# Final-layer MoE epilogue: RMS statistics and scaling taken straight from the PSUM accumulators, with the overflow branch and output stores reworked to match

A Trainium2 kernel in Tile, reviewed for correctness before it was run.

## The reference

~~~python
import math
import jax
import jax.numpy as jnp
from jax import lax
import numpy as np
D_MODEL = 1024
BATCH = 1
SEQ = 256
DEPTH = 2
CTX_LEN = 256
GRID_W = 64
NORM_EPS = 1e-6
DA_QK_DIM = 64
DA_V_DIM = 2 * DA_QK_DIM
DA_WIDTH = D_MODEL // 2
DA_HEADS = DA_WIDTH // DA_V_DIM
DA_QK_COLS = DA_HEADS * 2 * DA_QK_DIM
DA_COLS = 2 * DA_QK_COLS + DA_WIDTH
DA_QBLOCK = 128
ROPE_THETA = 10000.0
RW_HEAD_DIM = 64
RW_WIDTH = D_MODEL // 4
RW_HEADS = RW_WIDTH // RW_HEAD_DIM
RW_DECAY_RANK = 32
RW_ICL_RANK = 32
RW_GATE_RANK = 64
RW_DECAY_SCALE = 0.606531
RW_GN_EPS = 64e-5
RW_COLS = 3 * RW_WIDTH + 2 * RW_DECAY_RANK + 2 * RW_ICL_RANK + RW_GATE_RANK
ML_HEAD_DIM = 64
ML_WIDTH = D_MODEL - DA_WIDTH - RW_WIDTH
ML_HEADS = ML_WIDTH // ML_HEAD_DIM
ML_CHUNK = 128
ML_COLS = 4 * ML_WIDTH + 4 * ML_HEADS
IN_COLS = DA_COLS + RW_COLS + ML_COLS
MIX_WIDTH = DA_WIDTH + RW_WIDTH + ML_WIDTH
N_GROUPS = 4
EXPERTS_PER_GROUP = 8
N_EXPERTS = N_GROUPS * EXPERTS_PER_GROUP
TOP_K = 2
EXPERT_HIDDEN = D_MODEL // 2
MOE_BLOCK = 256
kernel_name = 'hybrid_diffattn_rwkv7_mlstm_hmoe_dit'
def rms_norm(x, g):
    xf = x.astype(jnp.float32)
    y = xf * lax.rsqrt(jnp.mean(xf * xf, axis=-1, keepdims=True) + NORM_EPS)
    return (y * g.astype(jnp.float32)).astype(x.dtype)
def layer_norm_nogain(y, eps):
    mu = jnp.mean(y, axis=-1, keepdims=True)
    var = jnp.mean(jnp.square(y - mu), axis=-1, keepdims=True)
    return (y - mu) * lax.rsqrt(var + eps)
def split_heads(u, h, d):
    return u.reshape(u.shape[:-1] + (h, d))
def neighbour_mean(z):
    zp = jnp.pad(z, ((0, 0), (1, 1), (0, 0)))
    return 0.5 * (zp[:, :-2] + zp[:, 2:])
def dwconv3(z, w, b):
    zp = jnp.pad(z, ((0, 0), (1, 1), (0, 0)))
    return zp[:, :-2] * w[0] + zp[:, 1:-1] * w[1] + zp[:, 2:] * w[2] + b
def axial_rope(u, row, col):
    half = DA_QK_DIM // 2
    nf = half // 2
    inv = ROPE_THETA ** (-jnp.arange(nf, dtype=jnp.float32) / nf)
    def rot(v, pos):
        ang = pos[:, None] * inv
        cos = jnp.cos(ang)[None, :, None, None, :]
        sin = jnp.sin(ang)[None, :, None, None, :]
        v1, v2 = v[..., :nf], v[..., nf:]
        return jnp.concatenate([v1 * cos - v2 * sin, v1 * sin + v2 * cos], axis=-1)
    uf = u.astype(jnp.float32)
    return jnp.concatenate([rot(uf[..., :half], row), rot(uf[..., half:], col)], axis=-1).astype(u.dtype)
def diff_attention(q, k, v, lam):
    B, Tq = q.shape[:2]
    nb = Tq // DA_QBLOCK
    qb = jnp.moveaxis(q.reshape((B, nb, DA_QBLOCK) + q.shape[2:]), 1, 0)
    scale = DA_QK_DIM ** -0.5
    def block(qi):
        s = jnp.einsum('bqhmd,bkhmd->bhmqk', qi, k).astype(jnp.float32) * scale
        p = jax.nn.softmax(s, axis=-1)
        a = p[:, :, 0] - lam * p[:, :, 1]
        return jnp.einsum('bhqk,bkhe->bqhe', a, v.astype(jnp.float32))
    o = lax.map(block, qb)
    return jnp.moveaxis(o, 0, 1).reshape((B, Tq) + o.shape[3:])
def da_heads(z):
    B, T = z.shape[:2]
    q = z[..., :DA_QK_COLS].reshape(B, T, DA_HEADS, 2, DA_QK_DIM)
    k = z[..., DA_QK_COLS:2 * DA_QK_COLS].reshape(B, T, DA_HEADS, 2, DA_QK_DIM)
    v = z[..., 2 * DA_QK_COLS:DA_COLS].reshape(B, T, DA_HEADS, DA_V_DIM)
    return q, k, v
def da_post(o, g, lam_init):
    B, T = o.shape[:2]
    return (rms_norm(o, g) * (1.0 - lam_init)).reshape(B, T, DA_WIDTH)
def rwkv_step(S, inp):
    r, w, kk, a, k, v = inp
    sa = jnp.einsum('dbhij,dbhj->dbhi', S, kk)
    S = S * w[..., None, :] - sa[..., :, None] * (kk * a)[..., None, :] + v[..., :, None] * k[..., None, :]
    return S, jnp.einsum('dbhij,dbhj->dbhi', S, r)
def rwkv_group(z, state0, mu, w0, w2, a0, a2, g2, k_k, k_a, r_k, ln_g, ln_b):
    z = z.astype(jnp.float32)
    z = z + mu * (neighbour_mean(z) - z)
    B, T = z.shape[:2]
    C, H, N = RW_WIDTH, RW_HEADS, RW_HEAD_DIM
    r, k, v = z[..., :C], z[..., C:2 * C], z[..., 2 * C:3 * C]
    o1 = 3 * C + 2 * RW_DECAY_RANK
    o2 = o1 + 2 * RW_ICL_RANK
    wd = z[..., 3 * C:o1].reshape(B, T, 2, RW_DECAY_RANK)
    ad = z[..., o1:o2].reshape(B, T, 2, RW_ICL_RANK)
    gd = z[..., o2:]
    decay = jnp.exp(-RW_DECAY_SCALE * jax.nn.sigmoid(w0 + jnp.einsum('btdr,drc->btdc', jnp.tanh(wd), w2)))
    a = jax.nn.sigmoid(a0 + jnp.einsum('btdr,drc->btdc', ad, a2))
    g = jax.nn.sigmoid(gd) @ g2
    kk = split_heads(k * k_k, H, N)
    kk = kk / jnp.maximum(jnp.sqrt(jnp.sum(kk * kk, axis=-1, keepdims=True)), 1e-12)
    kmod = split_heads(k[:, :, None, :] * (1.0 + (a - 1.0) * k_a), H, N)
    rh = split_heads(r, H, N)
    vh = split_heads(v, H, N)
    def shared(u):
        return jnp.stack([u, jnp.flip(u, 1)], 0).transpose(2, 0, 1, 3, 4)
    def per_dir(u):
        return jnp.stack([u[:, :, 0], jnp.flip(u[:, :, 1], 1)], 0).transpose(2, 0, 1, 3, 4)
    state, ys = lax.scan(rwkv_step, state0,
                         (shared(rh), per_dir(split_heads(decay, H, N)), shared(kk),
                          per_dir(split_heads(a, H, N)), per_dir(kmod), shared(vh)))
    y = (ys[:, 0] + jnp.flip(ys[:, 1], 0)).transpose(1, 0, 2, 3)
    y = layer_norm_nogain(y, RW_GN_EPS).reshape(B, T, C) * ln_g + ln_b
    bonus = jnp.sum(rh * r_k * (kmod[:, :, 0] + kmod[:, :, 1]), axis=-1, keepdims=True) * vh
    return (y + bonus.reshape(B, T, C)) * g, state
def mlstm_chunk_step(carry, inp):
    C0, n0, m0 = carry
    q, k, v, ig, lf = inp
    L = q.shape[-2]
    mask = jnp.tril(jnp.ones((L, L), dtype=bool))
    b = jnp.cumsum(lf, axis=-1)
    dmat = jnp.where(mask, b[..., :, None] - b[..., None, :] + ig[..., None, :], -jnp.inf)
    inter = b + m0[..., None]
    m = jnp.maximum(jnp.max(dmat, axis=-1), inter)
    s = jnp.einsum('...td,...sd->...ts', q, k) * jnp.exp(dmat - m[..., None])
    ie = jnp.exp(inter - m)
    num = jnp.einsum('...ts,...sd->...td', s, v) + ie[..., None] * jnp.einsum('...td,...ed->...te', q, C0)
    den = jnp.sum(s, axis=-1) + ie * jnp.einsum('...td,...d->...t', q, n0)
    h = num / jnp.maximum(jnp.abs(den), jnp.exp(-m))[..., None]
    b_last = b[..., -1]
    gam = b_last[..., None] - b + ig
    m_new = jnp.maximum(b_last + m0, jnp.max(gam, axis=-1))
    sc = jnp.exp(gam - m_new[..., None])
    carry_decay = jnp.exp(b_last + m0 - m_new)
    C_new = carry_decay[..., None, None] * C0 + jnp.einsum('...s,...se,...sd->...ed', sc, v, k)
    n_new = carry_decay[..., None] * n0 + jnp.einsum('...s,...sd->...d', sc, k)
    return (C_new, n_new, m_new), h
def mlstm_group(z, state0, conv_w, conv_b, gate_b, norm_g):
    z = z.astype(jnp.float32)
    B, T = z.shape[:2]
    W, H, d, L = ML_WIDTH, ML_HEADS, ML_HEAD_DIM, ML_CHUNK
    nc = T // L
    qk = jax.nn.silu(dwconv3(z[..., :2 * W], conv_w, conv_b))
    q = split_heads(qk[..., :W], H, d)
    k = split_heads(qk[..., W:], H, d) * (d ** -0.5)
    v = split_heads(z[..., 2 * W:3 * W], H, d)
    o = z[..., 3 * W:4 * W]
    gates = (z[..., 4 * W:] + gate_b).reshape(B, T, 2, 2, H)
    ig = gates[:, :, :, 0]
    lf = jax.nn.log_sigmoid(gates[:, :, :, 1])
    def shared(u):
        u = jnp.stack([u, jnp.flip(u, 1)], 0)
        return u.reshape(2, B, nc, L, H, d).transpose(2, 0, 1, 4, 3, 5)
    def per_dir(u):
        u = jnp.stack([u[:, :, 0], jnp.flip(u[:, :, 1], 1)], 0)
        return u.reshape(2, B, nc, L, H).transpose(2, 0, 1, 4, 3)
    state, hs = lax.scan(mlstm_chunk_step, state0,
                         (shared(q), shared(k), shared(v), per_dir(ig), per_dir(lf)))
    hs = hs.transpose(1, 2, 0, 4, 3, 5).reshape(2, B, T, H, d)
    h = layer_norm_nogain(hs[0] + jnp.flip(hs[1], 1), NORM_EPS).reshape(B, T, W) * norm_g
    return jax.nn.sigmoid(o) * h, state
def hier_moe(h, wg, bg, we, be, w_gu, w_down):
    f32 = jnp.float32
    N, D = h.shape
    hf = h.astype(f32)
    g_logits = hf @ wg.astype(f32) + bg.astype(f32)
    g_prob = jax.nn.softmax(g_logits, axis=-1)
    g_sel = jnp.argmax(g_logits, axis=-1)
    g_w = jnp.take_along_axis(g_prob, g_sel[:, None], axis=-1)
    e_logits = (hf @ we.astype(f32) + be.astype(f32)).reshape(N, N_GROUPS, EXPERTS_PER_GROUP)
    e_logits = jnp.take_along_axis(e_logits, g_sel[:, None, None], axis=1)[:, 0]
    top_p, top_i = lax.top_k(jax.nn.softmax(e_logits, axis=-1), TOP_K)
    slot_w = (g_w * top_p / jnp.sum(top_p, axis=-1, keepdims=True)).reshape(-1)
    slot_e = (g_sel[:, None] * EXPERTS_PER_GROUP + top_i).reshape(-1)
    M = N * TOP_K
    slot_tok = jnp.repeat(jnp.arange(N), TOP_K)
    order = jnp.argsort(slot_e)
    se, st, sw = slot_e[order], slot_tok[order], slot_w[order]
    counts = jnp.bincount(slot_e, length=N_EXPERTS)
    padded = (counts + MOE_BLOCK - 1) // MOE_BLOCK * MOE_BLOCK
    pad_end = jnp.cumsum(padded)
    dest = (pad_end - padded)[se] + jnp.arange(M) - (jnp.cumsum(counts) - counts)[se]
    n_blocks = -(-M // MOE_BLOCK) + N_EXPERTS
    xs = jnp.zeros((n_blocks * MOE_BLOCK, D), h.dtype).at[dest].set(h[st])
    block_e = jnp.minimum(jnp.searchsorted(pad_end, jnp.arange(n_blocks) * MOE_BLOCK, side='right'), N_EXPERTS - 1)
    def expert_block(args):
        xb, e = args
        gate, up = jnp.split(xb @ w_gu[e], 2, axis=-1)
        return (jax.nn.silu(gate) * up) @ w_down[e]
    ys = lax.map(expert_block, (xs.reshape(n_blocks, MOE_BLOCK, D), block_e)).reshape(-1, D)
    out = jnp.zeros((N, D), f32).at[st].add(ys[dest].astype(f32) * sw[:, None])
    return out.astype(h.dtype)
def setup_inputs(seed: int = 0) -> dict:
    key = jax.random.key(seed)
    ks = jax.random.split(key, 40)
    f32 = jnp.float32
    D = D_MODEL
    def nrm(i, shape, scale):
        return scale * jax.random.normal(ks[i], shape, f32)
    i_bias = nrm(25, (DEPTH, 2, 1, ML_HEADS), 0.1)
    f_bias = jnp.linspace(3.0, 6.0, ML_HEADS, dtype=f32) + nrm(26, (DEPTH, 2, 1, ML_HEADS), 0.1)
    return {
        'x': nrm(0, (BATCH, SEQ, D), 1.0),
        'c': nrm(1, (BATCH, D), 1.0),
        'ctx': nrm(2, (BATCH, CTX_LEN, D), 1.0),
        'c_ctx': nrm(3, (D,), 1.0),
        'ada_w': nrm(4, (DEPTH, D, 6 * D), 0.3 * D ** -0.5),
        'ada_b': nrm(5, (DEPTH, 6 * D), 0.01),
        'norm1_g': 1.0 + nrm(6, (DEPTH, D), 0.02),
        'norm2_g': 1.0 + nrm(7, (DEPTH, D), 0.02),
        'w_in': nrm(8, (DEPTH, D, IN_COLS), D ** -0.5),
        'w_out': nrm(9, (DEPTH, MIX_WIDTH, D), MIX_WIDTH ** -0.5),
        'da_lambda': nrm(10, (DEPTH, 4, DA_QK_DIM), 0.1),
        'da_subln_g': 1.0 + nrm(11, (DEPTH, DA_V_DIM), 0.02),
        'rw_shift_mu': jax.random.uniform(ks[12], (DEPTH, RW_COLS), f32),
        'rw_w0': nrm(13, (DEPTH, 2, RW_WIDTH), 0.5),
        'rw_w2': nrm(14, (DEPTH, 2, RW_DECAY_RANK, RW_WIDTH), 0.1 * RW_DECAY_RANK ** -0.5),
        'rw_a0': nrm(15, (DEPTH, 2, RW_WIDTH), 0.5),
        'rw_a2': nrm(16, (DEPTH, 2, RW_ICL_RANK, RW_WIDTH), 0.1 * RW_ICL_RANK ** -0.5),
        'rw_g2': nrm(17, (DEPTH, RW_GATE_RANK, RW_WIDTH), RW_GATE_RANK ** -0.5),
        'rw_k_k': 0.85 + nrm(18, (DEPTH, RW_WIDTH), 0.05),
        'rw_k_a': 1.0 + nrm(19, (DEPTH, RW_WIDTH), 0.05),
        'rw_r_k': nrm(20, (DEPTH, RW_HEADS, RW_HEAD_DIM), 0.1),
        'rw_ln_g': 1.0 + nrm(21, (DEPTH, RW_WIDTH), 0.02),
        'rw_ln_b': nrm(22, (DEPTH, RW_WIDTH), 0.01),
        'ml_conv_w': nrm(23, (DEPTH, 3, 2 * ML_WIDTH), 3 ** -0.5),
        'ml_conv_b': nrm(24, (DEPTH, 2 * ML_WIDTH), 0.01),
        'ml_gate_b': jnp.concatenate([i_bias, f_bias], axis=2).reshape(DEPTH, 4 * ML_HEADS),
        'ml_norm_g': 1.0 + nrm(27, (DEPTH, ML_WIDTH), 0.02),
        'router_wg': nrm(28, (DEPTH, D, N_GROUPS), D ** -0.5),
        'router_bg': nrm(29, (DEPTH, N_GROUPS), 0.01),
        'router_we': nrm(30, (DEPTH, D, N_EXPERTS), D ** -0.5),
        'router_be': nrm(31, (DEPTH, N_EXPERTS), 0.01),
        'exp_w_gu': nrm(32, (DEPTH, N_EXPERTS, D, 2 * EXPERT_HIDDEN), D ** -0.5),
        'exp_w_down': nrm(33, (DEPTH, N_EXPERTS, EXPERT_HIDDEN, D), EXPERT_HIDDEN ** -0.5),
        'final_g': 1.0 + nrm(34, (D,), 0.02),
    }
def reference(x, c, ctx, c_ctx, ada_w, ada_b, norm1_g, norm2_g, w_in, w_out, da_lambda, da_subln_g,
              rw_shift_mu, rw_w0, rw_w2, rw_a0, rw_a2, rw_g2, rw_k_k, rw_k_a, rw_r_k, rw_ln_g, rw_ln_b,
              ml_conv_w, ml_conv_b, ml_gate_b, ml_norm_g, router_wg, router_bg, router_we, router_be,
              exp_w_gu, exp_w_down, final_g):
    f32 = jnp.float32
    B, T, D = x.shape
    Tc = ctx.shape[1]
    ROWS = T // GRID_W
    row = jnp.repeat(jnp.arange(ROWS, dtype=f32), GRID_W)
    col = jnp.tile(jnp.arange(GRID_W, dtype=f32), ROWS)
    rw_state0 = jnp.zeros((2, B, RW_HEADS, RW_HEAD_DIM, RW_HEAD_DIM), f32)
    ml_state0 = (jnp.zeros((2, B, ML_HEADS, ML_HEAD_DIM, ML_HEAD_DIM), f32),
                 jnp.zeros((2, B, ML_HEADS, ML_HEAD_DIM), f32),
                 jnp.zeros((2, B, ML_HEADS), f32))
    cs = ctx
    for l in range(DEPTH):
        last = l == DEPTH - 1
        lam_init = 0.8 - 0.6 * math.exp(-0.3 * l)
        mod_x = jax.nn.silu(c) @ ada_w[l] + ada_b[l]
        mod_c = jax.nn.silu(c_ctx) @ ada_w[l] + ada_b[l]
        sh1x, sc1x, g1x, sh2x, sc2x, g2x = [m[:, None, :] for m in jnp.split(mod_x, 6, axis=-1)]
        sh1c, sc1c, g1c, sh2c, sc2c, g2c = jnp.split(mod_c, 6, axis=-1)
        zx = (rms_norm(x, norm1_g[l]) * (1.0 + sc1x) + sh1x) @ w_in[l]
        zc = (rms_norm(cs, norm1_g[l]) * (1.0 + sc1c) + sh1c) @ w_in[l]
        lq1, lk1, lq2, lk2 = da_lambda[l].astype(f32)
        lam = jnp.exp(jnp.sum(lq1 * lk1)) - jnp.exp(jnp.sum(lq2 * lk2)) + lam_init
        qc, kc, vc = da_heads(zc[..., :DA_COLS])
        qx, kx, vx = da_heads(zx[..., :DA_COLS])
        k_all = jnp.concatenate([kc, axial_rope(kx, row, col)], axis=1)
        v_all = jnp.concatenate([vc, vx], axis=1)
        att_x = da_post(diff_attention(axial_rope(qx, row, col), k_all, v_all, lam), da_subln_g[l], lam_init)
        rw_args = (rw_shift_mu[l], rw_w0[l], rw_w2[l], rw_a0[l], rw_a2[l], rw_g2[l],
                   rw_k_k[l], rw_k_a[l], rw_r_k[l], rw_ln_g[l], rw_ln_b[l])
        rw_c, rw_state = rwkv_group(zc[..., DA_COLS:DA_COLS + RW_COLS], rw_state0, *rw_args)
        rw_x, _ = rwkv_group(zx[..., DA_COLS:DA_COLS + RW_COLS], rw_state, *rw_args)
        ml_args = (ml_conv_w[l], ml_conv_b[l], ml_gate_b[l], ml_norm_g[l])
        ml_c, ml_state = mlstm_group(zc[..., DA_COLS + RW_COLS:], ml_state0, *ml_args)
        ml_x, _ = mlstm_group(zx[..., DA_COLS + RW_COLS:], ml_state, *ml_args)
        x = x + g1x * (jnp.concatenate([att_x, rw_x, ml_x], axis=-1).astype(x.dtype) @ w_out[l])
        moe_args = (router_wg[l], router_bg[l], router_we[l], router_be[l], exp_w_gu[l], exp_w_down[l])
        h2x = rms_norm(x, norm2_g[l]) * (1.0 + sc2x) + sh2x
        if last:
            x = x + g2x * hier_moe(h2x.reshape(B * T, D), *moe_args).reshape(B, T, D)
        else:
            att_c = da_post(diff_attention(qc, kc, vc, lam), da_subln_g[l], lam_init)
            cs = cs + g1c * (jnp.concatenate([att_c, rw_c, ml_c], axis=-1).astype(cs.dtype) @ w_out[l])
            h2c = rms_norm(cs, norm2_g[l]) * (1.0 + sc2c) + sh2c
            y = hier_moe(jnp.concatenate([h2c.reshape(B * Tc, D), h2x.reshape(B * T, D)], axis=0), *moe_args)
            cs = cs + g2c * y[:B * Tc].reshape(B, Tc, D)
            x = x + g2x * y[B * Tc:].reshape(B, T, D)
    return rms_norm(x, final_g)
_drawn_inputs = setup_inputs
def setup_inputs(seed=0):
    import zlib
    import numpy as np
    out = dict(_drawn_inputs(seed))
    spreads = {}
    factors = {'ada_b': 3.404,
     'norm1_g': 8.0,
     'norm2_g': 17.236,
     'da_lambda': 8.0,
     'da_subln_g': 64.0,
     'rw_w0': 10.005,
     'rw_w2': 64.0,
     'rw_a0': 3.073,
     'rw_a2': 8.0,
     'rw_k_k': 64.0,
     'rw_k_a': 8.0,
     'rw_ln_g': 64.0,
     'rw_ln_b': 64.0,
     'ml_conv_b': 64.0,
     'ml_norm_g': 64.0,
     'router_bg': 30.459,
     'router_be': 45.658,
     'final_g': 8.204,
     'ml_conv_w': 8.0,
     'ml_gate_b': 3.204}
    for name, (base, spread) in spreads.items():
        noise = np.random.default_rng([zlib.crc32(name.encode()), seed]).standard_normal(out[name].shape)
        drawn = base * np.exp(spread * noise) if base else spread * noise
        out[name] = jnp.asarray(drawn.astype(out[name].dtype))
    for name, factor in factors.items():
        out[name] = (out[name] * factor).astype(out[name].dtype)
    return out
~~~

## The kernel before

This version passed the check below.

Parts that the change does not touch are left out, as marked.

~~~python
import math
import concourse.bass as bass
import concourse.tile as tile
from concourse import mybir
F32 = mybir.dt.float32
F32R = mybir.dt.float32r
I32 = mybir.dt.int32
AF = mybir.ActivationFunctionType
ALU = mybir.AluOpType
AX = mybir.AxisListType
D = 1024
DEPTH = 2
KT = 8
EPS = 1e-6
DECAY = 0.606531
GN_EPS = 64e-5
NE = 32
SLOTS = (64, 32)
OVER = 64
BIG = 1.0e30
H_N = 24
L_N = 8
H1_N = 18
Q_N = 8
RING = 6
WM = (10, 10)
ND = (24, 0)
# ... lines 28 to 57 left out
WBLK = _blocks()
WOFF = {}
# ... lines 60 to 63 left out
WTOT = _o
PC = {}
# ... lines 66 to 70 left out
NP = _o
CC = {}
# ... lines 73 to 79 left out
NC_ = _o
ORDER = {
# ... lines 82 to 132 left out
def program(tc, I, out, dbg=None, stop=None):
# ... lines 134 to 137 left out
    cpool = es.enter_context(tc.tile_pool(name="cpool", bufs=1))
    ring = es.enter_context(tc.tile_pool(name="ring", bufs=RING))
    gpool = es.enter_context(tc.tile_pool(name="gpool", bufs=3))
    dram = es.enter_context(tc.tile_pool(name="dram", bufs=1, space=bass.MemoryType.DRAM))
    psum = es.enter_context(tc.tile_pool(name="psum", bufs=8, space=bass.MemoryType.PSUM))
    es.enter_context(tc.manual_schedule())
    PE, ACT, DVE, POOL, SP = nc.tensor, nc.scalar, nc.vector, nc.gpsimd, nc.sync
    MUL, ADD, SUB, MAX, MIN = ALU.mult, ALU.add, ALU.subtract, ALU.max, ALU.min
    def PS(shape=(128, 512), name="ps"):
        return psum.tile(list(shape), F32, tag="ps", name=name)
    def G(name):
        return gpool.tile([128, 4, 1024], F32, tag="g", name=name)
# ... lines 150 to 153 left out
    def ts(o, a, s1, s2, op0, op1=None, eng=None):
        if op1 is None:
            return (eng or DVE).tensor_scalar(o, a, s1, None, op0=op0)
        return (eng or DVE).tensor_scalar(o, a, s1, s2, op0=op0, op1=op1)
    def stt(o, a, s, b, op0, op1, **kw):
        return DVE.scalar_tensor_tensor(o, a, s, b, op0=op0, op1=op1, **kw)
    def mm(o, l, r, start=True, stop=True):
# ... lines 161 to 170 left out
    R = lambda ap: ap.bitcast(F32R)
    jsl = lambda j: slice(j * 128, (j + 1) * 128)
    QS = [slice(0, 64), slice(64, 128)]
    cst = cpool.tile([128, NC_], F32, name="cst")
# ... lines 175 to 183 left out
    modd = [dram.tile([2, 6 * D], F32, name=f"modd{l}") for l in range(DEPTH)]
    xd = dram.tile([512, D], F32, name="xd")
    spd = [dram.tile([4, 3, 128, 512], F32, name=f"spd{l}") for l in range(DEPTH)]
    xmd = [dram.tile([4, 4, 128, 256], F32, name=f"xmd{l}") for l in range(DEPTH)]
    bmd = [dram.tile([64, 512], F32, name=f"bmd{l}") for l in range(DEPTH)]
    bgd = [dram.tile([2, 2, 128, 512], F32, name=f"bgd{l}") for l in range(DEPTH)]
    cdd = [dram.tile([64, 4], F32, name=f"cdd{l}") for l in range(DEPTH)]
    ybd = dram.tile([512 * 4, 512], F32, name="ybd")
    lovr = [dram.tile([7 * NE, 512], F32, name=f"lovr{l}") for l in range(DEPTH)]
    lovw = [dram.tile([NE, 512], F32, name=f"lovw{l}") for l in range(DEPTH)]
    par, half, modc = {}, {}, {}
    for l in range(DEPTH):
        par[l] = cpool.tile([128, NP], F32, name=f"par{l}")
        half[l] = cpool.tile([128, NP], F32, name=f"half{l}")
        modc[l] = cpool.tile([128, 32, 2], F32, name=f"modc{l}")
# ... lines 199 to 204 left out
    nrm = [cpool.tile([128, 28], F32, name=f"nrm{l}") for l in range(DEPTH)]
    mhalf = cpool.tile([128, 16], F32, name="mhalf")
    DVE.memset(mhalf, -0.5)
    lnh = cpool.tile([128, 1], F32, name="lnh")
    DVE.memset(lnh, math.log(0.5))
    cc = cpool.tile([128, 8, 2], F32, name="cc")
    dma(cc, I["cc"])
    cs_ = cpool.tile([128, 8, 32], F32, name="cs_")
    DVE.memset(cs_, 0.0)
    sg0 = cpool.tile([128, 8, 2], F32, name="sg0")
# ... lines 215 to 217 left out
    def layer(l):
        last = l == DEPTH - 1
        TT0 = 2 if last else 0
        with tc.tile_pool(name=f"res{l}", bufs=1) as rp:
            rt = {"X": {}, "lg": rp.tile([128, 4 - TT0, 36], F32, name="lg")}
            right = rt["right"] = ExitStack()
            with tc.tile_pool(name=f"mix{l}", bufs=1) as hp:
                hr = right.enter_context(tc.tile_pool(name=f"mixr{l}", bufs=1, side="right"))
# ... lines 226 to 229 left out
            with tc.tile_pool(name=f"moe{l}", bufs=1) as mp:
# ... lines 231 to 233 left out
    def mix_phase(l, last, TT0, hp, hr, rp, rt):
# ... lines 235 to 237 left out
        def H(name, shape=(128, 512)):
            return hr.tile(list(shape), F32, tag="t2k", bufs=H_N, name=name)
        def Q(name, shape=(128, 1024)):
            return hp.tile(list(shape), F32, tag="t4k", bufs=Q_N, name=name)
        def H1(name, shape=(128, 256)):
            return hr.tile(list(shape), F32, tag="t1k", bufs=H1_N, name=name)
        def L(name, shape=(128, 512)):
            return hp.tile(list(shape), F32, tag="t2l", bufs=L_N, name=name)
        def S(name, shape):
            return hp.tile(list(shape), F32, tag="ts", bufs=16, name=name)
        def rsq(o, x, scale, eps, n):
            t = S("rsq", [128, 16])
            ts(t[:, :n], x, scale, eps, MUL, ADD)
# ... lines 251 to 256 left out
        def ada(la, pairs, first=None):
# ... lines 258 to 260 left out
            def load():
                g, k, i = loads[len(raw)]
                w = ring.tile([128, 1024], F32, tag="w", name="adaw")
# ... lines 264 to 371 left out
        def wload():
            off, w = WOFF[order[len(raws)]]
            raw = ring.tile([128, 1024], F32, tag="w", name="win")
# ... lines 375 to 430 left out
        def lam():
# ... lines 432 to 440 left out
            nlam = hp.tile([128, 1], F32, name="nlam")
            stt(nlam, le[:, 1:2], -lam_init, le[:, 0:1], ADD, SUB)
            sgl = hp.tile([128, 1], F32, name="sgl")
# ... lines 444 to 537 left out
        hmu = hp.tile([128, 8], F32, name="hmu")
        omu = hp.tile([128, 8], F32, name="omu")
        oka = hp.tile([128, 2], F32, name="oka")
# ... lines 541 to 659 left out
        AB = {}
        def rw_elem(d, b):
# ... lines 662 to 683 left out
            f = hp.tile([128, 8], F32, tag="fch", bufs=4, name="fch")
# ... lines 685 to 766 left out
        def rw_inverse():
# ... lines 768 to 770 left out
            E = Q("E", (128, 32, 32))
# ... lines 772 to 787 left out
        def rw_chunks(d, b):
# ... lines 789 to 804 left out
            U = H1("U", [128, 8, 32])
# ... lines 806 to 816 left out
        def rw_chain(d, b):
# ... lines 818 to 820 left out
            T = TT[d, b]
# ... lines 822 to 834 left out
            for step in range(4):
# ... lines 836 to 845 left out
                W = H1("W", [128, 2, 2, 64])
# ... lines 847 to 900 left out
                for c in order_:
                    ci = 2 * j + c
                    sts[c] = St
                    if not (step == 3 and c == order_[1]):
                        if St is None:
                            sn = hr.tile([128, 64], F32, tag="st", bufs=13, name="st")
                            POOL.tensor_copy(sn, Bf[c])
                            St = sn
                        else:
# ... lines 910 to 912 left out
                            sn = hr.tile([128, 64], F32, tag="st", bufs=13, name="st")
                            tf = hr.tile([128, 64], F32, tag="st", bufs=13, name="tf")
# ... lines 915 to 947 left out
        def rw_out(s):
# ... lines 949 to 955 left out
            Y = Yq[0][s]
# ... lines 957 to 959 left out
            for b in range(2):
# ... lines 961 to 968 left out
                if b == 0 and f"rw{l}" in dbg:
                    dma(dbg[f"rw{l}"][:, sl], y)
                yield
            flag(f"yrw{s}")
        ml = {"mk": {}, "mq": {}, "so": {}}
        def ml_post():
            yield "par"
            hmg = ml["hmg"] = hp.tile([128, 2], F32, name="hmg")
            ts(hmg, P(l, "mng"), 0.5, None, MUL)
            V1 = ml["V1"] = hr.tile([128, 4, 4, 65], F32, name="V1")
            POOL.memset(V1[:, :, :, 64:65], 1.0)
            for n in [x for x in order if x[0] == "m"]:
                yield ("z_" + n,)
# ... lines 982 to 992 left out
                elif n[1] == "o":
                    o = H(f"so{b}")
                    act(o[:, X0:], ps[:, X0:], AF.Tanh, scale=0.5)
                    flag("p_" + n)
                    ml["so"][b] = o
                else:
# ... lines 999 to 1002 left out
                    cw = lambda r: P(l, "cw", 4 * r + i)
                    act(o[:, t0:], ps[:, t0:], AF.Identity, scale=cw(1), bias=P(l, "cb", i))
                    flag("p_" + n)
                    yield
                    zs, os_ = seg(z), seg(o)
                    s0 = 1 if t0 else 0
                    stt(os_[:, s0:, 1:256], zs[:, s0:, 0:255], cw(0), os_[:, s0:, 1:256], MUL, ADD)
                    stt(os_[:, s0:, 0:255], zs[:, s0:, 1:256], cw(2), os_[:, s0:, 0:255], MUL, ADD)
                    act(z[:, t0:], o[:, t0:], AF.Tanh, scale=0.5)
                    yield
                    stt(o[:, t0:], z[:, t0:], 1.0, o[:, t0:], ADD, MUL)
                    ml["m" + n[1]][b] = o
                flag("ml_" + n)
        def ml_gates():
# ... lines 1017 to 1019 left out
            gi, gf = G2("gi"), G2("gf")
            POOL.memset(gi, 0.0)
            POOL.memset(gf, 0.0)
            for d in range(2):
                dma(gi[32 * d:32 * d + 4, :], gib[64 + 4 * d:68 + 4 * d, :])
# ... lines 1025 to 1027 left out
            act(t1, gf, AF.Abs)
            act(t1, t1, AF.Exp, scale=-1.0)
            act(t1, t1, AF.Ln, bias=1.0)
            yield
            lf = gf
            stt(lf, gf, 0.0, t1, MIN, SUB)
            bb = G2("bb")
            m = G2("m")
# ... lines 1036 to 1062 left out
            QA, QB = H("QA"), H("QB")
# ... lines 1064 to 1066 left out
            act(QA[64:128, :], t2, AF.Exp)
            act(QB[0:64, :], m, AF.Exp, scale=-1.0)
            t3 = G2("t3")
            tt(ch(t3), ch(uu), cdx.unsqueeze(2).to_broadcast([64, 4, 128]), ADD)
            act(QB[64:128, :], t3, AF.Exp)
            yield
            qcol = [H(f"qcol{i}", [128, 4, 128]) for i in range(2)]
            for i, q in enumerate((QA, QB)):
                ps = PS()
                for j in range(4):
                    tr(ps[:, jsl(j)], q[:, jsl(j)])
                act(qcol[i].rearrange("p a b -> p (a b)"), ps)
            cdb = hp.tile([128, 2, 2, 4], F32, name="cdb")
# ... lines 1080 to 1086 left out
            for d in range(2):
                NUM[d] = hr.tile([128, NT, 4, 65], F32, tag="num", bufs=2, name=f"num{d}")
# ... lines 1089 to 1093 left out
        NT = 4 - TT0
        NUM, TI = {}, {}
        def ml_head(h):
# ... lines 1097 to 1102 left out
            st_ = H("st_")
            act(st_[:, X0:], ps[:, X0:], AF.Copy, scale=0.03125)
            yield (f"ml_mv{b}",)
            for d in range(2):
# ... lines 1107 to 1110 left out
                for j in range(TT0, 4):
                    stt(ex[:, jsl(j)], ex[:, jsl(j)], ucol(j, d, h), ng, ADD, ADD)
                act(ex[:, X0:], ex[:, X0:], AF.Exp)
                yield
                tt(ex[:, X0:], ex[:, X0:], st_[:, X0:], MUL, POOL)
                yield
                po = PS((128, 4, 65))
# ... lines 1118 to 1132 left out
        def ml_inter(d):
# ... lines 1134 to 1136 left out
            for step in range(4):
                j = step if d == 0 else (1, 0, 3, 2)[step]
                t = jsl(j)
                pi = None
                if j >= TT0 and step > 0:
                    pi = [PS((128, 2, 65)) for _ in range(2)]
                    for hh in range(4):
                        q = QS[hh % 2]
                        mm(pi[hh % 2][:, hh // 2, :], mq[hh // 2][q, t], Cst[hh // 2][q, :])
                if step < 3:
                    vs = H("vs", [128, 4, 65])
                    tt(vs, V1[:, j], sccol(j, d).unsqueeze(2).to_broadcast([128, 4, 65]), MUL, POOL)
                yield
                if pi is not None:
# ... lines 1151 to 1154 left out
                if step < 3:
                    Cn = []
                    for b in range(2):
# ... lines 1158 to 1161 left out
                        cn = hr.tile([128, 65], F32, tag="cst", bufs=6, name="cn")
                        if step == 0:
                            ts(cn, pk, 0.03125, None, MUL)
                        else:
                            t4 = hr.tile([128, 65], F32, tag="cst", bufs=6, name="t4")
                            act(t4, pk, AF.Copy, scale=0.03125)
                            stt(cn, Cst[b], cdb[:, d, b, j:j + 1], t4, MUL, ADD)
                        Cn.append(cn)
                    Cst = Cn
                yield
            flag(f"mi{d}")
        def ml_out():
            yield ("mh0", "mh1", "mh2", "mh3", "mi0", "mi1")
            hsum = {jj: H(f"hs{jj}", [128, 2, 256]) for jj in range(S0, 2)}
            for d in range(2):
# ... lines 1177 to 1181 left out
                den = S("den", [128, NT, 4])
                stt(den, n[:, :, :, 64], -1.0, n[:, :, :, 64], MUL, MAX)
                tt(den, den, emcol(d), MAX)
                DVE.reciprocal(den, den)
                for jj in range(S0, 2):
# ... lines 1187 to 1191 left out
                    else:
                        t5 = H("t5", [128, 2, 4, 64])
                        tt(t5, n[:, i:i + 2, :, 0:64], rbc, MUL)
                        tt(hv, hv, t5, ADD, POOL)
                yield
            for s in range(S0, 2):
                yield from ln64(hsum[s], EPS, "mll", H)
                sl = slice(s * 256, (s + 1) * 256)
                for b in range(2):
                    ps = PS((128, 256))
# ... lines 1202 to 1206 left out
                    y = H1("mly")
                    act(y, ps, AF.Copy, scale=ml["hmg"][:, b:b + 1])
                    stt(y, ml["so"][b][:, sl], 1.0, y, ADD, MUL)
                    act(R(yh), y)
                    tt(R(yl), y, yh, SUB, POOL)
                    if b == 0 and f"ml{l}" in dbg:
                        dma(dbg[f"ml{l}"][:, sl], y)
                    yield
                flag(f"yml{s}")
# ... lines 1216 to 1228 left out
        def oproj():
# ... lines 1230 to 1238 left out
            def split(i):
                w = ring.tile([128, 2, 512], F32, tag="w", name="wout")
                act(R(w[:, 0]), ws[i])
                tt(R(w[:, 1]), ws[i], w[:, 0], SUB, POOL if i % 2 else None)
                ws[i] = w[:, 0], w[:, 1]
            for i in range(3):
# ... lines 1245 to 1249 left out
            for n in range(2):
                c = slice(n * 512, (n + 1) * 512)
                pss = {j: PS() for j in range(TT0, 4)}
                for k in ks:
# ... lines 1254 to 1265 left out
                for j in range(TT0, 4):
                    t = H("ot")
                    tt(t, pss[j], tail["g1", j // 2][:, c], MUL)
                    tt(rt["X"][j][:, c], rt["X"][j][:, c], t, ADD, POOL if n == 0 else None)
                yield
            flag("opa")
        def oprw(s):
            yield ("x", f"bg{s}")
            ws = {}
            for k in (4, 5):
                ws[k] = ring.tile([128, 1024], F32, tag="w", name="woutr")
                dma(ws[k], I["wout"][l, jsl(k), :])
            yield
            for k in (4, 5):
                tt(ws[k], ws[k], tail["g1", s], MUL, POOL)
            flag(f"opw{s}")
            yield (f"yrw{s}", "opa")
            for j in (2 * s, 2 * s + 1):
                for n in range(2):
                    c = slice(n * 512, (n + 1) * 512)
                    ps = PS()
                    for k in (4, 5):
# ... lines 1288 to 1291 left out
        def rows(s):
# ... lines 1293 to 1297 left out
            yield
            stt(A2, A2, 1.0, n2, ADD, MUL)
            tail["A2", s], tail["B2", s] = A2, B2
            flag(f"rows{s}")
        def router():
# ... lines 1303 to 1309 left out
            for s in range(S0, 2):
                stt(a2[:, s], modc[l][:, 24:32, s], 1.0, P(l, "n2g"), ADD, MUL)
                w = tail["wr", s] = wr[s - S0]
                tt(w, rout, a2[:, s].unsqueeze(2).to_broadcast([128, 8, 36]), MUL)
# ... lines 1314 to 1317 left out
            rs = hp.tile([2, 36], F32, name="rs_")
            act(rs, ps)
            for s in range(S0, 2):
                ps = PS((128, 36))
                mm(ps, ident[0:2, s:s + 1].to_broadcast([2, 128]), rs)
                b = tail["rb", s] = hp.tile([128, 36], F32, tag="rb", bufs=2, name="rb")
                tt(b, ps, rbt, ADD)
            flag("rtr")
        def tail_(j):
# ... lines 1327 to 1330 left out
            h = Q("h2")
            act(h, x, AF.Square, accum_out=ms)
            xT = Q("xT", [128, 8, 128])
            for q in range(2):
# ... lines 1335 to 1342 left out
            yield
            rsq(rs, ms, 1.0 / D, EPS, 1)
            pl = PS((128, 36))
            for k in range(KT):
                mm(pl, xT[:, k, :], tail["wr", s][:, k, :], k == 0, k == KT - 1)
            yield (f"rows{s}",)
            stt(rt["lg"][:, j - TT0, :], pl, rs, tail["rb", s], MUL, ADD)
            flag(f"lg{j}")
            stt(h, x, rs, tail["A2", s], MUL, MUL)
            tt(h, h, tail["B2", s], ADD)
            yield
            if f"h2{l}" in dbg:
                dma(dbg[f"h2{l}"][jsl(j - TT0), :], h)
            hh2, hl2 = (a[:, j - TT0, :] for a in rt["h2"])
            act(R(hh2), h)
            tt(R(hl2), h, hh2, SUB, POOL if j % 2 == 0 else None)
            flag(f"tl{j}")
        def zero():
            yield
            for j in range(4):
                POOL.dma_start(ybd[j * 512:(j + 1) * 512, :], I["zero"])
                yield
            flag("zero")
        def close():
            yield tuple(f"rwc{d}{b}1" for d in range(2) for b in range(2)) + \
                tuple(f"opw{s}" for s in range(S0, 2)) + ("opa", "rows1", "rtr", "bg1") + (() if last else ("ada1b",))
            rt["right"].close()
            rt["feed"] = feeder(l, last, rt["right"].enter_context(tc.tile_pool(name=f"w{l}", bufs=1, side="right")))
# ... lines 1371 to 1394 left out
    def routing(l, TT0, mp, temps, rt):
        NT = 4 - TT0
        T = 128 * NT
        SL, U = SLOTS[l], 64 // SLOTS[l]
        NU = NE // U
        lg = rt["lg"]
        used = [0] * len(temps)
        def RT(name, sh):
            n = math.prod(sh)
            i = next(i for i, u in enumerate(used) if u + n <= 1024)
            o = temps[i][:, used[i]:used[i] + n]
            used[i] += n
# ... lines 1407 to 1410 left out
        EQ = ALU.is_equal
# ... lines 1412 to 1416 left out
        def onehot(oh, v, mx, B, io, nm, n):
            eq, km = RT(nm + "e", (NT, n)), RT(nm + "m", (NT,))
            tt(eq, v, B(mx), EQ)
            stt(eq, eq, -64.0, io, MUL, ADD)
            DVE.tensor_reduce(km, eq, AX.X, MIN)
            tt(oh, eq, B(km), EQ)
# ... lines 1423 to 1437 left out
        el2 = RT("el2", (NT, 32))
        stt(el2, ohs[:, 0], -BIG, el, MUL, ADD)
        DVE.tensor_reduce(m12[:, 1], el2, AX.X, MAX)
        onehot(ohs[:, 1], el2, m12[:, 1], B32, io32, "o2", 32)
# ... lines 1442 to 1448 left out
        rkE = mp.tile([128, NT, 32], F32, name="rkE")
        stt(rkE, oh, -1024.0, pr, MUL, ADD)
        rt["rkE"] = rkE
        def rest():
# ... lines 1453 to 1455 left out
            rkT = mp.tile([32, T], F32, name="rkT")
            act(R(rkT), pt.rearrange("p a b -> p (a b)"))
            idr = mp.tile([32, 32], F32, name="idr")
# ... lines 1459 to 1465 left out
            rank = RT("rank", (NT, 32))
            stt(rank, oh, 1024.0, rkE, MUL, ADD)
            tmk = mp.tile([128, 2, NT, 2 if ND[l] else 1, 32], F32, name="tm")
            tm = tmk[:, :, :, 0]
# ... lines 1470 to 1492 left out
            wsl = rt["wsl"] = mp.tile([128, NU], F32, name="wsl")
            for x in range(U):
                r = slice(2 * SL * x, 2 * SL * (x + 1))
                DVE.tensor_copy(wsl[r], pl[r, x:32:U])
            if ND[l]:
                to = rt["to"] = mp.tile([128, 32], I32, name="to")
# ... lines 1499 to 1506 left out
            need = mp.tile([1, nb * 32 + 1], I32, name="need")
# ... lines 1508 to 1513 left out
    def feeder(l, last, pool):
        U = 64 // SLOTS[l]
        NU = NE // U
# ... lines 1517 to 1522 left out
        WT, slot_of = {}, {}
        free = [("g", 4)] * (1 if last else 0) + [("m", 2)] * WM[l] + [("r", 1)] * (RING - 1)
        left = {}
        nxt = [0]
        def wsrc(e, k, n):
            return I["gu"][l, e, :, k:k + n, :] if k < 8 else I["dn"][l, e, :, k - 8:k - 8 + n, :]
        def pump():
            while free and nxt[0] < len(seq):
                kind, cap = free.pop(0)
                if kind == "r":
                    w = ring.tile([128, 1024], F32, tag="w", name="wm")[:, None, :]
                elif kind == "g":
                    w = G("wm")
                else:
                    w = pool.tile([128, 2, D], F32, tag="wm", bufs=WM[l], name="wm")
# ... lines 1538 to 1542 left out
                while i < len(part):
                    n = 1
                    while i + n < len(part) and part[i + n] == (part[i][0], part[i][1] + n) and part[i][1] + n != 8:
                        n += 1
                    dma(w[:, i:i + n, :], wsrc(*part[i], n))
                    i += n
                for i, s in enumerate(part):
                    WT[s] = w[:, i, :]
                    slot_of[s] = sid
# ... lines 1552 to 1560 left out
    def moe_phase(l, last, TT0, rp, mp, rt):
        NT = 4 - TT0
        T = 128 * NT
        EQ = ALU.is_equal
        SL, U = SLOTS[l], 64 // SLOTS[l]
        NU, EG = NE // U, 2 * U
        def TB(name, sh, bufs):
            if name in first:
                return first.pop(name)
            return mp.tile([128] + list(sh), F32, tag=name, bufs=bufs, name=name)
        g2 = {s: mp.tile([128, D], F32, name=f"g2{s}") for s in range(TT0 // 2, 2)}
        fg = mp.tile([128, D], F32, name="fg") if last else None
        first = {}
        for n, sh, b in (("xs", (8, 128), 2), ("yy", (1024,), 4 if ND[l] else 2), ("xr", (512,), 2), ("rows", (512,), 1),
                         ("sel", (NT, EG, SL), 2), ("selt", (U, T), 2), ("at", (4, 64), 2), ("sil", (4, 64), 1),
                         ):
            first[n] = TB(n, sh, b)
        WT, done = rt["feed"]
        for s in g2:
            bcast_row(g2[s], flat(modd[l]), s * 6 * D + 5 * D, D)
        if last:
            bcast_row(fg, I["fing"], 0, D)
        routing(l, TT0, mp, [TB("yy", (1024,), 4 if ND[l] else 2) for _ in range(2)], rt)
        rkE = rt["rkE"]
        hh, hl = rt["h2"]
        io64 = C("sm")
        GU, ACTV, AT, PY, XS, PX, SEL, SELT, Y = {}, {}, {}, {}, {}, {}, {}, {}, {}
# ... lines 1588 to 1591 left out
        def gather(sel, m, n):
            c = slice(n * 512, (n + 1) * 512)
            ps = PS()
            for j in range(NT):
                for i, h in enumerate((hh, hl)):
                    mm(ps[0:m], R(sel[:, j]), R(h[:, j, c]), j + i == 0, j + i == NT)
            xr = TB("xr", (512,), 2)
            act(xr[0:m], ps[0:m])
            return xr
# ... lines 1601 to 1605 left out
        def stageA(g, i):
            n = i % 2
            if i == 0:
                s = SEL[g] = TB("sel", (NT, EG, SL), 2)
                select(s, rkE[:, :, EG * g:EG * g + EG], EG)
            if i < 2:
                PX[g, n] = gather(SEL[g].rearrange("p j e s -> p j (e s)"), 128, n)
                return
            if n == 0:
                XS[g] = TB("xs", (8, 128), 2)
            turn(XS[g][:, 4 * n:4 * n + 4], PX.pop((g, n)), 128)
        def gate_up(ps, xs, w, k):
            for i in range(2):
                mm(ps[QS[i], :], xs[:, k, :], w[:, i * 512:(i + 1) * 512], k == 0, k == 7)
        def evacuate(ps):
            rows = TB("rows", (512,), 1)
            act(rows, ps)
            return rows
        share = lambda x, i: slice((2 * x + i) * SL, (2 * x + i + 1) * SL)
        def stageB(u, k):
            if k == 0:
# ... lines 1627 to 1636 left out
        def swiglu(rows, U=U):
# ... lines 1638 to 1641 left out
            v = lambda a: a.rearrange("p f (x s) -> p f x s", x=U)
            sil = TB("sil", (4, 64), 1)
            act(v(sil), p5[:, :, :, 0, :], AF.Silu)
            at = TB("at", (4, 64), 2)
            tt(v(at), v(sil), p5[:, :, :, 1, :], MUL)
            return at
# ... lines 1648 to 1650 left out
        def parts(ps, w, U=U):
            yy = TB("yy", (1024,), 4 if ND[l] else 2)
            ys = [yy[:, 0:512], yy[:, 512:1024]]
            SL = 64 // U
            for n in range(2):
                for x in range(U):
                    q, o = (slice((2 * x + i) * SL, (2 * x + i + 1) * SL) for i in (n, 1 - n))
                    act(R(ys[n][q, :]), ps[q, :], AF.Copy, scale=w[q])
                    stt(R(ys[n][o, :]), ps[q, :], w[q], ys[n][q, :], MUL, SUB)
            return ys
        def stageD(u, f):
# ... lines 1662 to 1667 left out
            for x in range(U):
                done(U * u + x, 8 + f)
            if f == 3 and u < ND[l]:
                y = TB("yy", (1024,), 4 if ND[l] else 2)[:, 0:512]
                act(y, PY.pop(u), AF.Copy, scale=rt["wsl"][:, u:u + 1])
                POOL.indirect_dma_start(ybd, bass.IndirectOffsetOnAxis(ap=rt["to"][:, u:u + 1], axis=0), y, None,
                                        bounds_check=2047, oob_is_err=False)
            elif f == 3 and U == 2:
                y, ps = TB("yy", (1024,), 4 if ND[l] else 2), PY.pop(u)
                stt(ps, ps, rt["wsl"][:, u:u + 1], gh, MUL, MUL)
                Y[u] = [y[:, 0:512], y[:, 512:1024]]
                act(R(Y[u][0]), ps)
# ... lines 1680 to 1682 left out
        def rows_of(u):
# ... lines 1684 to 1686 left out
            for x in range(U):
                e = U * u + x
                mm(ps[n * x:n * x + n], v(rt["idr"][:, e:e + 1]).to_broadcast([32, n]), v(rt["rkT"]))
            s = SELT[u] = TB("selt", (U, T), 2)
            for n in range(U):
                ts(R(s[:, n]), ps, C("pm") if U == 1 else C("pm32")[:, n:n + 1], None, EQ)
        def add(j, n, ps):
            c = slice(n * 512, (n + 1) * 512)
            tt(ps, ps, g2[j // 2][:, c], MUL)
            tt(rt["X"][j][:, c], rt["X"][j][:, c], ps, ADD)
        def stageS(e, i):
            j, n = i // 2, i % 2
            if last:
                for h in range(2):
                    mm(acc[j, n], R(SELT[e][:, n, jsl(j)]), R(Y[e][h]), e + h == 0, e == NU - 1 and h == 1)
            else:
                ps = PS()
                for x in (e - 1, e):
                    mm(ps, R(SELT[x][:, 0, jsl(j)]), R(Y[x][n]), x < e, x == e)
                add(j, n, ps)
        acc = {}
        if last:
            for j in range(NT):
                for n in range(2):
                    acc[j, n] = PS(name="acc")
        for i in range(4):
            stageA(0, i)
        NS = 2 * NT
        YB = {}
# ... lines 1716 to 1718 left out
        def collect(i):
            j, n = i // 2, i % 2
            y = YB[i] = TB("yy", (1024,), 4 if ND[l] else 2).rearrange("p (s c) -> p s c", s=2)
            dma(y, ybd[4 * j * 128:4 * (j + 1) * 128, :].rearrange("(p s a) c -> p s a c", s=2, a=2)[:, :, n, :])
        def collected(i):
            j, n = i // 2, i % 2
            c = slice(n * 512, (n + 1) * 512)
            y = YB.pop(i)
            tt(y[:, 0], y[:, 0], y[:, 1], ADD)
            tt(y[:, 0], y[:, 0], g2[j // 2][:, c], MUL)
            tt(rt["X"][j][:, c], rt["X"][j][:, c], y[:, 0], ADD)
        for e in range(NU + 2):
            g = (e + 1) // 2 if e % 2 and e + 1 < NU else None
            if U == 2 and e == 1:
                gh = mp.tile([128, 512], F32, name="gh")
                for q in range(4):
                    act(gh[32 * q:32 * q + 32], g2[1][32 * q:32 * q + 32, q % 2 * 512:q % 2 * 512 + 512])
            if last and e == NU - 5:
                for j, n in acc:
                    mm(acc[j, n], ident, rt["X"][j + TT0][:, n * 512:(n + 1) * 512], False, False)
            if e == NU - 3:
                some = nc.values_load(rt["need"][0:1, 0:1], min_val=0, max_val=1)
            if e == 1:
                rt["rest"]()
            for k in range(8):
                if e < NU:
                    stageB(e, k)
                if g is not None and k % 2 == 0:
                    stageA(g, k // 2)
                if last and k == 0 and 1 <= e <= NU:
                    rows_of(e - 1)
                if not last and k == 4 and ND[l] + 2 <= e <= NU and e % 2 == 0:
                    rows_of(e - 2)
                    rows_of(e - 1)
                if k == 1 and 1 <= e <= NU:
                    AT[e - 1] = swiglu(ACTV.pop(e - 1))
                if k == 3 and 1 <= e <= NU:
                    for f in range(4):
                        stageD(e - 1, f)
                if (e, k) in cols:
                    m = cols.index((e, k))
                    if m >= 2:
                        collected(m - 2)
                    if m < 2 * NT:
                        collect(m)
                if last and e >= 2 and k < 4:
                    for i in range(k * NS // 4, (k + 1) * NS // 4):
                        stageS(e - 2, i)
                if not last and e >= ND[l] + 3 and e % 2 and k < 3:
                    for i in range((k * NS + 2) // 3, ((k + 1) * NS + 2) // 3):
                        stageS(e - 2, i)
        if last:
            for j in range(NT):
                for n in range(2):
                    c = slice(n * 512, (n + 1) * 512)
                    if n:
                        DVE.tensor_copy(rt["X"][j + TT0][:, c], acc[j, n])
                    else:
                        act(rt["X"][j + TT0][:, c], acc[j, n])
        need = rt["need"]
        nb = -(-(T - SL) // OVER)
        with tc.If(some > 0):
            pw_ = lambda: TB("xr", (512,), 2)[:, 0:32 * NT].rearrange("p (a b) -> p a b", b=32)
            we = pw_()
            tt(we, rt["ohw"][:, 0], rt["ohw"][:, 1], ADD)
            for j in range(NT):
                dma(lovw[l][:, j * 128:(j + 1) * 128].rearrange("e p -> p e"), we[:, j, :])
            for r in range(nb):
                rr = pw_()
                ts(rr, rkE, -float(SL + OVER * r), None, ADD)
                for j in range(NT):
                    dma(lovr[l][r * NE:(r + 1) * NE, j * 128:(j + 1) * 128].rearrange("e p -> p e"), rr[:, j, :])
            with tc.For_i(0, nb * NE, 1) as i:
                here = nc.values_load(need[0:1, bass.ds(i + 1, 1)], min_val=0, max_val=1)
                with tc.If(here > 0):
                    e = i % NE
                    col, wcol, row = TB("ocol", (NT, 1), 1), TB("owc", (NT, 1), 1), TB("selt", (U, T), 2)[:, 0]
                    dma(col, lovr[l][bass.ds(i, 1), 0:T].rearrange("a (j p) -> p j a", p=128))
                    dma(wcol, lovw[l][bass.ds(e, 1), 0:T].rearrange("a (j p) -> p j a", p=128))
                    dma(row, lovr[l][bass.ds(i, 1), 0:T].to_broadcast([128, T]))
                    sel = TB("sel", (NT, 1, 64), 2)
                    select(sel, col, 1)
                    xs = TB("xs", (8, 64), 2)
                    for n in range(2):
                        turn(xs[:, 4 * n:4 * n + 4], gather(sel[:, :, 0], 64, n), 64)
                    pw = PS((128, 1))
                    for h in range(2):
                        for j in range(NT):
                            mm(pw[QS[h], :], sel[:, j, 0, :], wcol[:, j, :], j == 0, j == NT - 1)
                    w = TB("ow", (1,), 1)
                    act(w, pw)
                    ps = PS()
                    for k in range(8):
                        wt = ring.tile([128, 1024], F32, tag="w", name="ow")
                        dma(wt, I["gu"][l, bass.ds(e, 1), :, k, :].rearrange("a p c -> p (a c)"))
                        gate_up(ps, xs, wt, k)
                    at = swiglu(evacuate(ps), 1)
                    py = PS()
                    for f in range(4):
                        wt = ring.tile([128, 1024], F32, tag="w", name="ow")
                        dma(wt, I["dn"][l, bass.ds(e, 1), :, f, :].rearrange("a p c -> p (a c)"))
                        down(py, at, wt, f)
                    ys = parts(py, w, 1)
                    ts(R(row), row, C("pm"), None, EQ)
                    for j in range(NT):
                        for n in range(2):
                            po = PS()
                            mm(po, R(row[:, jsl(j)]), R(ys[n]))
                            add(j + TT0, n, po)
        for j in range(TT0, 4):
            x = rt["X"][j]
            if f"xo{l}" in dbg:
                dma(dbg[f"xo{l}"][jsl(j), :], x)
        for j in range(TT0, 4) if last else ():
            x = rt["X"][j]
            m_ = TB("fm", (2,), 2)
            h = TB("xs", (8, 128), 2).rearrange("p a b -> p (a b)")
            act(h, x, AF.Square, accum_out=m_[:, 0:1])
            ts(m_[:, 0:1], m_[:, 0:1], 1.0 / D, EPS, MUL, ADD)
            POOL.tensor_tensor(m_[:, 1:2], m_[:, 0:1], mhalf[:, 0:1], op=ALU.pow)
            stt(h, x, m_[:, 1:2], fg, MUL, MUL)
            dma(out[jsl(j - TT0), :], h)
    carry = {}
    for l in range(DEPTH):
        layer(l)
        if stop and stop.endswith(str(l)):
            break
    es.close()
def _consts():
    import numpy as np
    f = np.float32
    c = np.zeros((128, NC_), f)
    def put(n, a):
        a = np.asarray(a, f).reshape(a.shape[0], -1)
        c[:a.shape[0], CC[n][0]:CC[n][0] + a.shape[1]] = a
    i = np.arange(128)
    s, t = i[:, None], i[None, :]
    put("id", np.eye(128))
    pm = np.zeros((128, 128))
    for g in range(4):
        for k in range(16):
            pm[32 * g + 16 + k, 32 * g + k] = -1
            pm[32 * g + k, 32 * g + 16 + k] = 1
    put("perm", pm)
    inv = (f(10000.0) ** (-np.arange(16, dtype=f) / f(16))).astype(f)
    tok = np.arange(256)
    row, col = (tok // 64).astype(f), (tok % 64).astype(f)
    ang = np.zeros((128, 256), f)
    for p in range(128):
        ang[p] = (row if p % 64 < 32 else col) * inv[p % 16]
    put("cos", np.cos(ang))
    put("sin", np.sin(ang))
    m4 = np.zeros((128, 2, 128))
    u = s % 64, t[:, :64]
    m3 = np.zeros((3, 128, 2, 64))
    for d in range(2):
        st = s < t if d == 0 else s > t
        inc = st | (s == t)
        m4[:, d] = np.where(inc, 0, -BIG)
        st = u[0] < u[1] if d == 0 else u[0] > u[1]
        m3[0, :, d] = st
        m3[1, :, d] = st | (u[0] == u[1])
        m3[2, :, d] = -1.0 * (st & (u[0] // 32 == u[1] // 32))
    put("neg", m4)
    put("mND", np.stack((m3[0], m3[2]), 2))
    put("mI", m3[1])
    put("bd", u[0] // 32 == u[1] // 32)
# ... lines 1886 to 1889 left out
    put("rst64", np.tile(tt_ % 64 != 0, (128, 1)))
    put("rst128", np.tile(tt_ % 128 != 0, (128, 1)))
    put("hsel", (i[:, None] // 64) == np.arange(2)[None])
    put("ie", np.tile(np.arange(32), (128, 1)))
    put("iot4", np.tile(np.arange(4), (128, 1)))
    put("s64", np.tile(i % 64, (128, 1)))
    put("sm", np.tile(np.arange(64) - 1024, (128, 1)))
# ... lines 1897 to 1960 left out
def kernel(**inputs):
# ... lines 1962 to 1965 left out
    for n, a in _layout(inputs).items():
        arrays[f"in_{n}_dram"] = a
        I[n] = nc.dram_tensor(f"in_{n}_dram", a.shape, mybir.dt.from_np(a.dtype), kind="ExternalInput").ap()
    out = nc.dram_tensor("out_0_dram", (256, D), F32, kind="ExternalOutput").ap()
# ... lines 1970 to 1974 left out
~~~

## The change

In the last layer the four PSUM accumulators already hold residual plus MoE output, so the epilogue should norm them in place instead of first copying them to `X` and re-reading that. Each half row is squared with an accumulated sum as soon as its accumulator is finished. The rare overflow branch copies the accumulators to `X`, adds its corrections there, writes them back and redoes the squares. After the branch each half is scaled by the row factor and `fg` and stored as soon as it is ready.

~~~diff
--- before.py
+++ after.py
@@ -1766,19 +1766,25 @@
                         stageS(e - 2, i)
                 if not last and e >= ND[l] + 3 and e % 2 and k < 3:
                     for i in range((k * NS + 2) // 3, ((k + 1) * NS + 2) // 3):
                         stageS(e - 2, i)
-        if last:
-            for j in range(NT):
-                for n in range(2):
-                    c = slice(n * 512, (n + 1) * 512)
-                    if n:
-                        DVE.tensor_copy(rt["X"][j + TT0][:, c], acc[j, n])
-                    else:
-                        act(rt["X"][j + TT0][:, c], acc[j, n])
+        outs = [(j, n, rt["X"][j + TT0][:, n * 512:(n + 1) * 512]) for j in range(NT) for n in range(2)] if last else []
+        fm = [mp.tile([128, 4], F32, name=f"fm{j}") for j in range(NT)] if last else []
+        hs = [TB("xs", (8, 128), 2).rearrange("p a b -> p (a b)") for _ in fm]
+        def squares():
+            for j, n, x in outs:
+                a, o = acc[j, n], hs[j][:, n * 512:(n + 1) * 512]
+                if n and j == NT - 1:
+                    DVE.tensor_copy(x, a)
+                    stt(o, x, 1.0 / D, x, MUL, MUL, accum_out=fm[j][:, n:n + 1])
+                else:
+                    act(o, a, AF.Square, scale=D ** -0.5, accum_out=fm[j][:, n:n + 1])
+        squares()
         need = rt["need"]
         nb = -(-(T - SL) // OVER)
         with tc.If(some > 0):
+            for j, n, x in outs:
+                DVE.tensor_copy(x, acc[j, n])
             pw_ = lambda: TB("xr", (512,), 2)[:, 0:32 * NT].rearrange("p (a b) -> p a b", b=32)
             we = pw_()
             tt(we, rt["ohw"][:, 0], rt["ohw"][:, 1], ADD)
             for j in range(NT):
@@ -1824,21 +1830,19 @@
                         for n in range(2):
                             po = PS()
                             mm(po, R(row[:, jsl(j)]), R(ys[n]))
                             add(j + TT0, n, po)
-        for j in range(TT0, 4):
-            x = rt["X"][j]
-            if f"xo{l}" in dbg:
-                dma(dbg[f"xo{l}"][jsl(j), :], x)
-        for j in range(TT0, 4) if last else ():
-            x = rt["X"][j]
-            m_ = TB("fm", (2,), 2)
-            h = TB("xs", (8, 128), 2).rearrange("p a b -> p (a b)")
-            act(h, x, AF.Square, accum_out=m_[:, 0:1])
-            ts(m_[:, 0:1], m_[:, 0:1], 1.0 / D, EPS, MUL, ADD)
-            POOL.tensor_tensor(m_[:, 1:2], m_[:, 0:1], mhalf[:, 0:1], op=ALU.pow)
-            stt(h, x, m_[:, 1:2], fg, MUL, MUL)
-            dma(out[jsl(j - TT0), :], h)
+            for j, n, x in outs:
+                DVE.tensor_copy(acc[j, n], x)
+            squares()
+        for j, h in enumerate(hs):
+            m_ = fm[j]
+            stt(m_[:, 2:3], m_[:, 0:1], EPS, m_[:, 1:2], ADD, ADD)
+            POOL.tensor_tensor(m_[:, 3:4], m_[:, 2:3], mhalf[:, 0:1], op=ALU.pow)
+            for n in range(2):
+                c = slice(n * 512, (n + 1) * 512)
+                stt(h[:, c], acc[j, n], m_[:, 3:4], fg[:, c], MUL, MUL)
+                dma(out[jsl(j), c], h[:, c])
     carry = {}
     for l in range(DEPTH):
         layer(l)
         if stop and stop.endswith(str(l)):
~~~

## The check

The check is the build for the chip, then a run in the instruction-level simulator with its race detector on. The run must end, and the outputs must be finite and agree with the reference within bounds. The ways it can end:

A. it passes
B. a data race: two accesses to the same memory (SBUF, PSUM or DRAM) that nothing orders, a PSUM bank conflict among them
C. a semaphore race: a wait that different increments can meet, or an increment or clear that is not ordered with a wait and can change what the wait sees
D. deadlock or hang: instructions wait on each other for ever, whether the build finds the cycle, the simulator stops, or the run times out
E. NaN or inf turns up in an output or on the way
F. wrong values: finite, but they differ from the reference by more than the check allows
G. a read of memory that was never written or still holds another tile's data, or an access out of bounds
H. the build refuses the kernel: no space, an operand or instruction that the hardware rules do not allow, or a check of the builder such as low-precision accumulation
I. the chip stops the program with an error

## The review, before the run

Numbers for the last layer: `TT0 = 2`, `NT = 2`, `T = 256`, `SL = 32`, `U = 2`, `NU = 16`. Then `outs` has four entries, and `fm` and `hs` have two each. In layer 0 all three lists are empty, so `squares()` and the copies do nothing there.

**Slots of tag "xs" (least trust).** `hs = [TB("xs", (8, 128), 2)... for _ in fm]` takes two tiles of a tag with `bufs=2`.
- The entry in `first` was popped long before by `XS[0]`. Both calls therefore reach `mp.tile(..., tag="xs", bufs=2)`.
- `XS[6]` and `XS[7]` are last read by `stageB` at e = 13 and e = 15, so the two `hs` tiles can take those slots.
- Their first writes are in the `squares()` call before `tc.If(some > 0)`.
- Their last accesses are `stt(h[:, c], ...)` and `dma(out[jsl(j), c], h[:, c])`, after the If. A tile's release depends on all its accessors, so both slots are held across the whole If.

Inside the If, the `For_i` body still has `xs = TB("xs", (8, 64), 2)`, first written by `turn(xs[:, 4 * n:4 * n + 4], ...)`.
- That makes three live tiles for two slots.
- The third needs `hs[0]` or `hs[1]` released. That release waits for the final scaling and store, which come after the If containing this write.
- The cycle does not depend on `some`: the body is scheduled whether or not the branch is taken at run time.
- The old code took its `h = TB("xs", ...)` after the If, so the loop's `xs` always found a slot.
- Nothing else frees one: the `squares()` inside the branch rewrites the same two tiles and does not end their lives.

**PSUM slots.** The four `acc` tiles now also live through the If, leaving four of eight banks.
- In the loop, each of `gather`, `turn`, `pw`, `ps`, `py` and `po` is drained before many more are needed.
- The main loop already ran with `acc` held. Safe.

**Tag "fm".** It is replaced by separately named tiles `fm0` and `fm1` of four columns each. Columns 0 and 1 are written by `accum_out`, 2 by the sum, 3 by `pow`. Every column is written before it is read.

**Other tags in the branch.** "xr", "sel", "selt", "yy", "rows", "at" and "sil" gain no long-lived holder.

**Ordering.** `acc` is read by ACT and DVE, then possibly rewritten by `DVE.tensor_copy(acc[j, n], x)`. Tile tracks these accesses and generates the waits. No matmul accumulates onto the DVE-written banks, so the PSUM written-bits do not matter here.

**Overflow values.** `X` is filled from `acc` at the head of the If, and `add(j + TT0, n, po)` updates it. It is copied back and the squares are redone, overwriting the old sums. This is consistent.

**Numerics.** ACT squares `x * D**-0.5`, giving x²/D. The DVE path computes `(x / D) * x`. `stt(m_[:, 2:3], m_[:, 0:1], EPS, m_[:, 1:2], ADD, ADD)` gives mean square plus EPS, and `pow` with -0.5 gives the factor. This matches `rms_norm`.

**Operand rules.** The final `stt` has one PSUM tensor (`acc`) and one SBUF tensor (`fg`). The DVE square reads the SBUF copy `x` twice rather than PSUM twice, which respects the Trainium skill's PSUM page: one PSUM tensor input per VectorE instruction. POOL touches only SBUF.

**Output indices.** `out[jsl(j), c]` with j in 0..1 covers the same 256 rows as the old `jsl(j - TT0)`, in two column halves.

The slot cycle on "xs" is not closed by any line. It should surface while the kernel is built, as a scheduling deadlock and before any value is computed.

A 5%, B 1%, C 1%, D 85%, E 1%, F 2%, G 2%, H 3%, I 0%.

Forecast: D.

## The result

The version deadlocked.

~~~text
DeadlockException: Deadlock detected!
Tile ps_15120 (needed by I-15084, BassTileLoopBlock from kernel.py::1797) is waiting for a slot of tag 'ps' (without tag= or offset=, a tile's tag is its name) of pool 'psum' (bufs=8); only 4 of that tag's slots are held (by acc_13023, acc_13024, acc_13025, acc_13026), but this control-flow block can't start until as many are free as its body uses.
If the tiles on a line above must be live at the same time, raise bufs= for their tag or give some of them another tag.
  line 1974, in kernel: with tile.TileContext(nc) as tc:
~~~

## Why

The builder refuses the kernel over PSUM slots of tag `ps`. The change stretches the life of the four accumulators across a loop block that needs their slots.

**The holder.** Only the last layer makes accumulators: `acc[j, n] = PS(name="acc")`, with NT = 2 and two halves, so four tiles. `PS` gives them tag `ps` in pool `psum`, which has `bufs=8`. These are the four `acc_...` tiles in the message.

**Code order in the version after the change.**
1. The matmuls of the expert loop fill `acc`, and `squares()` reads it.
2. `with tc.If(some > 0):` opens, and `DVE.tensor_copy(x, acc[j, n])` reads it.
3. `with tc.For_i(0, nb * NE, 1) as i:` follows. Counting lines from the diff header puts this at 1797, the line of the waiting `BassTileLoopBlock`.
4. After the loop come `DVE.tensor_copy(acc[j, n], x)`, the second `squares()` and `stt(h[:, c], acc[j, n], m_[:, 3:4], fg[:, c], MUL, MUL)`.

A slot is released only after every accessor of its tile. The accessors in step 4 stand behind the loop, so the accumulators hold four slots while the loop waits to start. The loop waits for slots, and the accesses that would release them wait for the loop.

**Why four free slots are not enough.** The message says the block cannot start until as many slots are free as its body uses. The printed body allocates two `ps` tiles through `gather`, one each for `pw`, `ps` and `py`, and NT * 2 = 4 for `po`. That is nine on a tag of eight, before anything in the omitted lines. How the builder counts "uses" is not shown, but its count was above four.

**Why the old version built.** Its copies of `acc` into `X` stood before the If and were the last accesses to `acc`. All eight slots could be free when the loop block came. The loop body itself did not change.

**Repair (not run).** One repair is to make `acc` dead before the control-flow block.
- Put the copies of `acc` into `rt["X"]` back in front of the If.
- Drop both `tensor_copy` loops over `outs` inside the branch.
- Let the second `squares()` and the final `stt` read `x` instead of `acc[j, n]`.

This removes the cycle on `ps` rather than silencing a check. The old epilogue, which passed, has the same shape. Raising `bufs`, as the message offers, is no way out: each slot is a 2 KiB bank, and the Trainium skill's PSUM page gives eight banks per partition.

**A second place to mend.** `hs` holds both slots of tag `xs` (`bufs=2`) from the first `squares()` to the stores after the If, while the loop body takes another `xs` tile. By the same rule this would also be a cycle. The repair should take scratch tiles inside `squares()` and fresh ones in the final loop, not run. The message names only `ps`, so no run settles whether `xs` would have stopped the build too.

The four-column `fm` tiles, the `D ** -0.5` scaling and the half-row stores have no part in the reported deadlock.

## On a chip

The build ends in this exception, so no program exists that could harm a chip. The refusal rests on the builder's rule about slots for control-flow blocks, as its message states it; whether the loop could run in the four remaining banks under another schedule is not shown.

## The review in hindsight

The letter was right, but the deadlock the tool reported is one the review had cleared. Under "PSUM slots" it saw that the `acc` tiles "now also live through the If, leaving four of eight banks", then wrote that each tile "is drained before many more are needed" and that "The main loop already ran with `acc` held. Safe."

That comparison fails. The main loop is `for e in range(NU + 2)`, unrolled Python in which a slot can pass from tile to tile. The overflow code is `tc.For_i`, a block scheduled as a unit. The review did not ask what such a block needs free before it starts, nor count the `PS` calls in its body. Nine are printed, against four free slots. The old copies of `acc`, placed just before `tc.If`, were also a sign.

The "xs" argument uses the right pattern: a tile written before the block, read after it, on a tag the block needs. It follows from the printed code, but the message neither confirms nor excludes it. Applying the same pattern to `acc` would have given the reported cause.

## What to carry to other kernels

When a change makes a tile live from before a loop block to after it, count the tiles of the same tag that the block's body allocates. The block may need that many slots free at its start, even if straight-line code would reuse them one after another. An unrolled Python loop that ran with those slots held proves nothing for a `For_i` body. With PSUM one answer is to end the long life before the block, since there are only eight banks to share out.
